# A change to a kernel

A Trainium2 kernel in Tile. Each change is traced through the code before it is run; then its result is given, and at the end why.

## The inputs

From the reference program:

~~~python
D_MODEL = 1024
BATCH = 1
SEQ = 512
DEPTH = 1
DEC_BATCH = 1
DEC_SEQ = 64
PAST_LEN = 256
CHUNK = 64
N_META = 16
Q_BLOCK = 128
EPS = 1e-6
NEG_INF = -1e30
A_HEADS = 8
A_HEAD_DIM = 64
A_V_DIM = 2 * A_HEAD_DIM
A_QK_WIDTH = A_HEADS * 2 * A_HEAD_DIM
A_V_WIDTH = A_HEADS * A_V_DIM
A_SCALE = A_HEAD_DIM ** -0.5
N_BUCKETS = 32
MAX_DISTANCE = 128
B_HEADS = 8
B_HEAD_DIM = 128
B_WIDTH = B_HEADS * B_HEAD_DIM
B_SCALE = B_HEAD_DIM ** -0.5
CONV_WIDTH = 4
GDN_BLOCK = 64
D_FF = 4 * D_MODEL
OFF_KA = A_QK_WIDTH
OFF_VA = OFF_KA + A_QK_WIDTH
OFF_B = OFF_VA + A_V_WIDTH
OFF_Z = OFF_B + 3 * B_WIDTH
OFF_BETA = OFF_Z + B_WIDTH
OFF_ALPHA = OFF_BETA + B_HEADS
OFF_GA = OFF_ALPHA + B_HEADS
OFF_GB = OFF_GA + D_MODEL
N_IN = OFF_GB + D_MODEL
SPLITS = (OFF_KA, OFF_VA, OFF_B, OFF_Z, OFF_BETA, OFF_ALPHA, OFF_GA, OFF_GB)
kernel_name = "hybrid_diffattn_gdn_stream_step"
~~~

The reference program's inputs, by name, type and shape:

~~~text
x_prompt: float32 [1, 512, 1024]
x_sample: float32 [1, 64, 1024]
cache_attn_k: float32 [1, 1, 256, 8, 128]
cache_attn_v: float32 [1, 1, 256, 8, 128]
state_gdn: float32 [1, 1, 8, 128, 128]
state_conv: float32 [1, 1, 3, 3072]
meta_tokens: float32 [16, 1024]
rel_bias: float32 [32, 8]
norm1: float32 [1, 1024]
w_in: float32 [1, 1024, 9232]
b_gate: float32 [1, 2, 1024]
q_norm: float32 [1, 64]
k_norm: float32 [1, 64]
lambda_q1: float32 [1, 64]
lambda_k1: float32 [1, 64]
lambda_q2: float32 [1, 64]
lambda_k2: float32 [1, 64]
sub_norm: float32 [1, 128]
conv_w: float32 [1, 4, 3072]
A_log: float32 [1, 8]
dt_bias: float32 [1, 8]
gdn_norm: float32 [1, 128]
w_br_a: float32 [1, 1024, 1024]
w_br_b: float32 [1, 1024, 1024]
w_out: float32 [1, 1024, 1024]
norm2: float32 [1, 1024]
w_up: float32 [1, 1024, 4096]
w_down: float32 [1, 4096, 1024]
~~~

## The kernel

This version passes the check below. Parts that the changes do not touch are left out, as marked.

~~~python
from collections import deque
from contextlib import ExitStack
import concourse.bass as bass
import concourse.tile as tile
from concourse import mybir
from concourse._compat import with_exitstack
F32 = mybir.dt.float32
F32R = mybir.dt.float32r
I32 = mybir.dt.int32
AF = mybir.ActivationFunctionType
ALU = mybir.AluOpType
AX = mybir.AxisListType
PSUM = bass.MemoryType.PSUM
DRAM = bass.MemoryType.DRAM
P = 128
KC = 8
D = 1024
T = 592
TP = 528
H = 8
TILES = [(0, 80), (80, 128), (208, 128), (336, 128), (464, 128)]
NT = 5
SPLIT = 336
HALVES = ((0, SPLIT), (SPLIT, T))
N0, TQ = 16, 576
QHALVES = ((0, 288), (288, 576))
QTILES = [(0, 128), (128, 128), (256, 128), (384, 128), (512, 64)]
OFF_QA, OFF_KA, OFF_VA, OFF_B, OFF_Z, OFF_BA, OFF_GA, OFF_GB = 0, 1024, 2048, 3072, 6144, 7168, 7184, 8208
EPS = 1e-6
A_SCALE = 64 ** -0.5
B_SCALE = 128 ** -0.5
LAM0 = 0.2
NB = 32
BVW = 720
NEG = -1e30
PG = 3
QUANTUM = 8
AHEAD, BACKLOG, BANK = -600, 6000, 0
SC = 3
WT = 2
HELD = 3
MASKED = -32768.0
THR = [0, 1, 2, 3, 4, 5, 6, 7, 8, 12, 16, 23, 32, 46, 64, 91]
class Pace:
    FIX = {"PE": 20, "DVE": 65, "ACT": 180, "POOL": 110, "SP": 450, "SW": 1000}
    def __init__(self):
        self.t = dict.fromkeys(self.FIX, 0.0)
        self.uses = {}
        self.ready = 0.0
        self.dma = 0.0
        self.stores = []
    @staticmethod
    def region(x):
        x = x if hasattr(x, "ap") else x[:]
        (s0, n0), rest = x.ap[0], x.ap[1:]
        n = sum(abs(s) * (c - 1) for s, c in rest) + 1
        if x.space == DRAM or s0 == 0:
            return x.tensor.name, (0, 1, x.offset, x.offset + s0 * (n0 - 1) + n)
        p, f = divmod(x.offset, s0)
        return x.tensor.name, (p, p + n0, f, f + n)
    def free(self, x):
        return max([u[2] for u in self.uses.get(self.region(x[:])[0], [])], default=0.0)
    def store(self, queue, dst, src):
        k, r = self.region(src)
        self.stores.append((self.after(k, r, "", False), (k, self.region(dst)[0]), lambda: queue.dma_start(dst, src)))
    def flush(self, now=1e30, key=None):
        go = [s for s in self.stores if key in s[1] or key is None and s[0] <= now]
        self.stores = [s for s in self.stores if s not in go]
        for s in go:
            s[2]()
    def fresh(self, x, t):
        self.uses[self.region(x[:])[0]] = [((0, P, 0, 1 << 30), "", t, True)]
    def after(self, key, r, eng, write):
        t = 0.0
        for q, e, end, w in self.uses.get(key, ()):
            if (write or w) and q[0] < r[1] and r[0] < q[1] and q[2] < r[3] and r[2] < q[3]:
                t = max(t, end + (0 if e == eng else 60))
        return t
    def use(self, key, r, eng, end, write):
        old = self.uses.get(key, [])
        if write:
            old = [u for u in old if not (r[0] <= u[0][0] and u[0][1] <= r[1] and r[2] <= u[0][2] and u[0][3] <= r[3])]
        self.uses[key] = old[-40:] + [(r, eng, end, write)]
    def cost(self, eng, op, out, ins):
        n = 1
        for d in (ins[0] if op == "tensor_reduce" else out).shape[1:]:
            n *= d
        if eng == "PE":
            a, b = (13, 0.87) if op == "transpose" else (18, 1.65) if ins[0].dtype == F32 else (5, 0.42)
        elif eng == "ACT":
            a, b = 60, 0.9
        elif eng == "DVE":
            a, b = 70, 0.55 if op in ("tensor_copy", "tensor_scalar", "memset") else 1.05
        else:
            a, b = 110, {"scalar_tensor_tensor": 1.37, "tensor_tensor": 2.1, "tensor_scalar": 0.92, "memset": 0.83}.get(op, 3.4)
        return a + b * n
    def note(self, eng, op, a, kw):
        aps = [x for x in list(a) + list(kw.values()) if hasattr(x, "shape")]
        outs = [kw["accum_out"]] if "accum_out" in kw else []
        if op == "tensor_tensor_reduce":
            outs.append(a[-1])
        out, ins = aps[0], [x for x in aps[1:] if all(x is not o for o in outs)]
        outs.append(out)
        dma = op == "dma_start"
        refs = [(*self.region(x), False) for x in ins if x.space != DRAM or "dram" not in x.tensor.name]
        refs += [(*self.region(x), True) for x in outs]
        begin = max([self.t[eng]] + [self.after(k, r, eng, w) for k, r, w in refs])
        if dma:
            self.t[eng] = begin + (60 if eng == "ACT" else self.FIX[eng])
            n = 4
            for d in out.shape:
                n *= d
            self.dma = max(self.dma, begin + 1250) + n / 360
            end = self.dma + 900
        else:
            end = self.t[eng] = begin + self.cost(eng, op, out, ins)
            if eng in ("DVE", "POOL"):
                end += 100
        for k, r, w in refs:
            self.use(k, r, "" if dma else eng, end, w)
        if not (dma and out.space == DRAM):
            self.ready = max(self.ready, end)
class Engine:
    def __init__(self, pace, eng, name):
        self.pace, self.eng, self.nm = pace, eng, name
    def __getattr__(self, op):
        f = getattr(self.eng, op)
        def call(*a, **kw):
            if op == "dma_start":
                self.pace.flush(key=self.pace.region(a[1])[0])
            r = f(*a, **kw)
            self.pace.note("SW" if op == "dma_start" and self.nm == "POOL" else self.nm, op, a, kw)
            return r
        return call
class Chain:
    def __init__(self, gen):
        self.gen, self.ready, self.done = gen, 0.0, False
class Tags:
    def __init__(self, pace, pl, **bufs):
        self.pace, self.pl, self.bufs, self.ring = pace, pl, bufs, {}
    def when(self, tag, n):
        ring, m = self.ring.get(tag, ()), self.bufs.get(tag, 1)
        return max([self.pace.free(x) for x in list(ring)[:max(0, len(ring) + n - m)]], default=0.0)
    def tile(self, shape, dtype, name, tag):
        n = self.bufs.get(tag, 1)
        x = self.pl.tile(shape, dtype, name=name, tag=tag, bufs=n)
        ring = self.ring.setdefault(tag, deque())
        if len(ring) == n:
            old = ring.popleft()
            self.pace.flush(key=self.pace.region(old[:])[0])
            self.pace.fresh(x, self.pace.free(old))
        ring.append(x)
        return x
class Task:
    def __init__(self, nm, src, c0, body, need=None):
        self.nm, self.src, self.c0, self.body, self.last = nm, src, c0, body, None
        self.need = need or (lambda: True)
@with_exitstack
def stream_step_kernel(
    ctx: ExitStack,
    tc: tile.TileContext,
    consts: bass.AP,
    onehot: bass.AP,
    x_prompt, x_sample, cache_k, cache_v, state_gdn, state_conv, meta, rel_bias,
    norm1, w_in, b_gate, q_norm, k_norm, lq1, lk1, lq2, lk2, sub_norm,
    conv_w, a_log, dt_bias, gdn_norm, w_br_a, w_br_b, w_out, norm2, w_up, w_down,
    y_prompt, y_sample, k_prompt, v_prompt, gdn_prompt, conv_prompt,
    k_sample, v_sample, gdn_sample, conv_sample,
):
    nc = tc.nc
    pace = Pace()
    V, S, G, TE, Q = (Engine(pace, e, n) for e, n in ((nc.vector, "DVE"), (nc.scalar, "ACT"), (nc.gpsimd, "POOL"),
                                                      (nc.tensor, "PE"), (nc.sync, "SP")))
    ctx.enter_context(tc.manual_schedule())
    def pool(name, side="left", **kw):
        return tc.tile_pool(name=name, bufs=1, side=side, reuse_waits="tile", **kw)
    dp = ctx.enter_context(tc.tile_pool(name="dram", bufs=1, space=DRAM))
    pg = Tags(pace, ctx.enter_context(tc.tile_pool(name="pg", bufs=1, space=PSUM)), pg=PG)
    pt = Tags(pace, ctx.enter_context(tc.tile_pool(name="pt", bufs=1, space=PSUM)), pt=8 - PG)
    cp = ctx.enter_context(pool("const"))
    wp = Tags(pace, ctx.enter_context(pool("weights")), wh=2, wl=2, wr0=1, wr4=1)
    gp = Tags(pace, ctx.enter_context(pool("gates")), gth=3, st=3)
    def bank(name):
        return pt.tile([P, 512], F32, name=name, tag="pt")
    def flat(ap, offset, dims):
        return bass.AP(tensor=ap.tensor, offset=ap.offset + offset, ap=dims)
    small_n = [0]
    def small(pl, n, tag):
        small_n[0] += 1
        return pl.tile([P, n], F32, name=f"{tag}{small_n[0]}", tag=tag)
    def rsqrt(pl, ss, n, scale, eps, rows=P, tag="rs", out=None):
        v, t = (small(pl, n, tag + x) for x in "vt")
        y = small(pl, n, tag + "y") if out is None else out
        v_, y_, t_ = v[:rows], y[:rows], t[:rows]
        V.tensor_scalar(v_, ss, scale, eps, ALU.mult, ALU.add)
        V.tensor_scalar(y_.bitcast(I32), v_.bitcast(I32), -0.5, 1597463007.0, ALU.mult, ALU.add)
        rsqrt_steps(v_, y_, t_)
        return y
    def rsqrt_steps(v_, y_, t_):
        k = 0.375
        V.scalar_tensor_tensor(t_, y_, -1.0, v_, ALU.mult, ALU.mult)
        V.tensor_tensor(t_, t_, y_, ALU.mult)
        V.scalar_tensor_tensor(t_, t_, 10.0 / 3, t_, ALU.add, ALU.mult)
        V.scalar_tensor_tensor(y_, t_, 5.0, y_, ALU.add, ALU.mult)
        V.scalar_tensor_tensor(t_, y_, -0.5 * k ** 3, v_, ALU.mult, ALU.mult)
        V.tensor_tensor(t_, t_, y_, ALU.mult)
        V.scalar_tensor_tensor(y_, t_, 1.5 * k, y_, ALU.add, ALU.mult)
    def split(hi, lo, src):
        S.copy(hi, src)
        V.tensor_tensor(lo, src, hi.bitcast(F32), ALU.subtract)
    def store(dst, src):
        pace.store(Q, dst, src)
    def copy(out, x):
        (S.copy if pace.t["ACT"] <= pace.t["DVE"] else V.tensor_copy)(out, x)
    def VG(out, n):
        return V if max(pace.t["DVE"], pace.t["PE"]) + 1.05 * n <= max(pace.t["POOL"], pace.t["PE"]) + out * n else G
    chains, done = [], set()
    def has(*names):
        return lambda: all(n in done for n in names)
    def stream(tasks):
        raw, wts = {}, {}
        def load(i, k):
            if i < len(tasks) and tasks[i].src is not None:
                t = tasks[i]
                def go():
                    raw[i, k] = wp.tile([P, 4, 256], F32, name=f"wr_{t.nm}{k}", tag=f"wr{k}")
                    (Q if "start" in done else S).dma_start(
                        raw[i, k], t.src[k * P:(k + 4) * P, t.c0:t.c0 + 256].rearrange("(k p) n -> p k n", p=P))
                pace.stores.append((wp.when(f"wr{k}", 1), ((i, k),), go))
                if "start" not in done:
                    pace.flush(key=(i, k))
        def split_hi(i, k):
            pace.flush(key=(i, k))
            if (i, k) in raw:
                if k == 0:
                    wts[i] = [wp.tile([P, KC, 256], F32R, name=f"{x}_{tasks[i].nm}", tag=x) for x in ("wh", "wl")]
                S.copy(wts[i][0][:, k:k + 4], raw[i, k])
        def split_lo(i, k):
            if (i, k) in raw:
                hi, lo = (x[:, k:k + 4] for x in wts[i])
                VG(2.1, 1024).tensor_tensor(lo, raw.pop((i, k)), hi.bitcast(F32), ALU.subtract)
# ... lines 242 to 264 left out
    def drive(until):
        idle = 0
        while not until():
# ... lines 268 to 273 left out
            for c in list(chains):
                now = pace.t["PE"]
                if c.ready > now + AHEAD or max(pace.t[e] for e in ("DVE", "ACT", "POOL")) > now + BACKLOG:
                    continue
                pace.ready = 0.0
# ... lines 279 to 284 left out
    def feat(xh, xl, nm, evac, m=P, ms=(0, P), halves=QHALVES, after="start"):
        def body(w):
# ... lines 287 to 289 left out
            for h, (a, b) in parts:
                while len(full) == PG:
                    yield False
                ps = pg.tile([P, 512], F32, name=f"pg_{nm}{h}{a}", tag="pg")
# ... lines 294 to 306 left out
    def tok(xh, xl, nm, evac):
        def body(w):
            for t, (c0, n_) in enumerate(TILES):
                ps = pg.tile([P, 512], F32, name=f"pg_{nm}{t}", tag="pg")
                n = 0
                for kc in range(KC):
                    for xx, ww in ((xh, w[0]), (xl, w[0]), (xh, w[1])):
                        TE.matmul(ps[:n_, :256], xx[:, kc, c0:c0 + n_], ww[:, kc, :], start=n == 0, stop=n == 3 * KC - 1)
                        n += 1
                        if n % QUANTUM == 0 and n < 3 * KC:
                            yield
                evac(t, n_, ps[:n_, :256])
                yield
        return body
    cst = cp.tile([P, 3 * P], F32, name="cst")
    ident = cst[:, 0:128]
    UP = (cst[:, 128:256], cst[:, 256:384])
    identr = cp.tile([P, P], F32R, name="identr")
    onesr = cp.tile([P, P], F32R, name="onesr")
    lowr = cp.tile([P, 2, P], F32R, name="lowr")
    nmr = cp.tile([P, 2, P], F32R, name="nmr")
    kn_bc = cp.tile([P, 64], F32, name="kn_bc")
    vec1 = cp.tile([P, 120], F32, name="vec1")
    vec2 = cp.tile([P, 75], F32, name="vec2")
# ... lines 331 to 334 left out
    bgh = cp.tile([P, 16], F32, name="bgh")
    lam = cp.tile([P, 1], F32, name="lam")
    g_t = cp.tile([P, NT, 8], F32, name="g_t")
    beta_t = cp.tile([P, NT, 8], F32, name="beta_t")
    gh_t = cp.tile([P, NT, 8], F32R, name="gh_t")
    gl_t = cp.tile([P, NT, 8], F32R, name="gl_t")
    kdec = cp.tile([P, NT, 8], F32, name="kdec")
    egl = cp.tile([P, NT + 1, 8], F32, name="egl")
    rn = cp.tile([P, 4, 2, NT, 4], F32, name="rn")
    cs_t = cp.tile([P, 2, 72], F32, name="cs_t")
    bv_d = dp.tile([H, BVW], F32, name="bv_d")
    bias_d = dp.tile([H, P, BVW], F32, name="bias_d")
    th_d = [[dp.tile([P, TQ], F32, name=f"th_d{i}{j}") for j in range(KC)] for i in range(2)]
    qkv_d = [[dp.tile([P, 640 if i == 2 else T], F32, name=f"qkv_d{i}{j}") for j in range(4)] for i in range(3)]
    at_d = [dp.tile([H, P, NT, P], F32, name=f"at_d{i}") for i in range(3)]
    z_d, oa_d, mb_d = ([dp.tile([P, TQ], F32, name=f"{nm}{j}") for j in range(KC)] for nm in ("z_d", "oa_d", "mb_d"))
    ob_d = dp.tile([H, P, T], F32, name="ob_d")
    m_d = [dp.tile([4, 20, 32, 32], F32, name=f"m_d{i}") for i in range(2)]
    yi_d = [dp.tile([80, 1024], F32, name=f"yi_d{i}") for i in range(2)]
    hp_cm = pool("hidden")
    hp = hp_cm.__enter__()
    hh = hp.tile([P, KC, T], F32R, name="hh")
    hl = hp.tile([P, KC, T], F32R, name="hl")
    hq, lq = (x[:, :, N0:T] for x in (hh, hl))
    ob = [x[:, :, 0:TQ] for x in (hh, hl)]
    def load_x(pl, t, nm):
        xt = pl.tile([P, D], F32, name=f"x_{nm}{t}", tag="xt")
        if t == 0:
            Q.dma_start(xt[0:16], meta)
            Q.dma_start(xt[16:80], x_prompt[0, 0:64])
        elif t < 4:
            Q.dma_start(xt, x_prompt[0, 128 * t - 64:128 * t + 64])
        else:
            Q.dma_start(xt[0:64], x_prompt[0, 448:512])
            Q.dma_start(xt[64:128], x_sample[0])
        return xt
    def begin(sp):
        n1_bc = sp.tile([P, D], F32, name="n1_bc", tag="n1")
        ss = sp.tile([P, NT], F32, name="ss", tag="ss")
        v1 = sp.tile([P, P], F32, name="v1", tag="v1")
        v2 = sp.tile([P, P], F32, name="v2", tag="v2")
# ... lines 376 to 392 left out
        def square(t):
            n = TILES[t][1]
            jk = sp.tile([P, D], F32, name=f"jk{t}", tag="jk")
            S.activation(jk[:n], xts[t][:n], AF.Square, accum_out=ss[:n, t:t + 1])
            xns[t] = sp.tile([P, D], F32, name=f"xn{t}", tag="xn")
            G.tensor_tensor(xns[t][:n], xts[t][:n], n1_bc[:n], ALU.mult)
        def scale(t, r):
            n = TILES[t][1]
            V.tensor_scalar(xns[t][:n], xns[t][:n], r[:n], None, ALU.mult)
        def turn(t):
            c0, n = TILES[t]
            for q in range(2):
                pv = bank(f"pxt{t}{q}").rearrange("p (k c) -> p k c", k=4)
                for k in range(4):
                    TE.transpose(pv[:, k, :n], xns[t][:n, (4 * q + k) * P:(4 * q + k + 1) * P], ident[:n, :n])
                split(hh[:, 4 * q:4 * q + 4, c0:c0 + n], hl[:, 4 * q:4 * q + 4, c0:c0 + n], pv[:, :, :n])
# ... lines 409 to 435 left out
    def ba_load(sp):
        raw = sp.tile([P, KC, 16], F32, name="ba_r", tag="a2")
        ba.extend([sp.tile([P, KC, 16], F32R, name=f"ba_{x}", tag=f"ba{x}") for x in "hl"])
        G.dma_start(raw, w_in[0][:, OFF_BA:OFF_BA + 16].rearrange("(k p) n -> p k n", p=P))
        split(ba[0], ba[1], raw)
    def prepare(sp):
        low, half = (sp.tile([P, 2, P], F32, name=x, tag="a2") for x in ("low", "half"))
        bc = sp.tile([P, 16], F32, name="bc", tag="bc")
        lam_bc = sp.tile([P, 256], F32, name="lam_bc", tag="a2")
# ... lines 445 to 457 left out
        sms = sp.tile([P, 9, NT, 16], F32, name="sms", tag="L")
# ... lines 459 to 486 left out
        V.scalar_tensor_tensor(pl, pl, 1.0, s1, ALU.add, ALU.mult)
        V.tensor_scalar(av, av, 0.0, None, ALU.max)
        V.scalar_tensor_tensor(pl, pl, 2.0, av, ALU.mult, ALU.add)
        V.scalar_tensor_tensor(g_t, pl, -1.0, nea[:, None, :].to_broadcast([P, NT, 8]), ALU.mult, ALU.mult)
# ... lines 491 to 503 left out
        lp = sp.tile([P, 2, 64], F32, name="lp", tag="lp")
# ... lines 505 to 512 left out
        rb = sp.tile([NB, H], F32, name="rb", tag="rb")
        oh = sp.tile([NB, BVW], F32, name="oh", tag="L")
        bvs = sp.tile([H, BVW], F32, name="bvs", tag="Yb")
# ... lines 516 to 525 left out
        hide = sp.tile([64, 4, 64], F32, name="hide", tag="hide")
# ... lines 527 to 531 left out
    PIECES = (((0, TP, 0), (TP, T, 3)), ((0, 80, 0), (128, 576, -48), (576, 640, -45)))
    def conv_silu(i, pre, ch, dst, nm, padded):
        while i > 1 and f"cv{i - 2}" not in done:
            yield
        cv = db.tile([P, 595], F32, name=f"cv_{nm}", tag="cv")
# ... lines 537 to 557 left out
    def finish_convs(n):
        while len(convs) > n:
            for _ in convs.popleft().gen:
                pass
    def new_qkv(g, part):
        return db.tile([P, 4, 640 if part == 2 else T], F32, name=f"{'qkv'[part]}T{g}", tag=f"{'qkv'[part]}T")
    def delta_tasks(g):
        out = []
        for part, c in ((1, 0), (1, 1), (0, 0), (0, 1), (2, 0), (2, 1)):
            def evac(h, ps, a, b, part=part, c=c):
# ... lines 568 to 570 left out
                if a == 0:
                    finish_convs(1 + 2 * g)
                    pl, tag = (gp, "gth") if g and h else (db, "pre")
                    pre = qkv[nm] = pl.tile([P, 598], F32, name=f"pre_{nm}", tag=tag)
# ... lines 575 to 589 left out
    def delta(g):
# ... lines 591 to 602 left out
        ktok = [db.tile([P, 4, P], F32, name=f"ktok{g}{t}", tag="ktok") for t in range(NT)]
        intra = [db.tile([P, 4, P], F32, name=f"intra{g}{t}", tag="intra") for t in range(NT)]
        M = db.tile([P, NT, 4, P], F32, name=f"M{g}", tag="M")
# ... lines 606 to 609 left out
        for s in range(NT + 1):
# ... lines 611 to 616 left out
            if s:
                t, n = s - 1, TILES[s - 1][1]
                for i in range(8):
                    jk = db.tile([P, P], F32, name=f"djk{g}{t}{i}", tag="djk")
# ... lines 621 to 638 left out
        for s in range(NT + 2):
# ... lines 640 to 646 left out
            if 0 <= t1 < NT:
# ... lines 648 to 663 left out
                decs[t1], egs[t1] = (db.tile([P, 4, P], F32, name=f"{x}{g}{t1}", tag="a2") for x in ("dec", "eg"))
# ... lines 665 to 672 left out
            if s < NT:
# ... lines 674 to 676 left out
                gus[s] = [db.tile([P, 4, P], F32R, name=f"gu{g}{s}{i}", tag="a2") for i in range(2)]
# ... lines 678 to 686 left out
        L = db.tile([P, 1024], F32, name=f"L{g}", tag="L")
        Yb = db.tile([P, 1024], F32, name=f"Yb{g}", tag="Yb")
# ... lines 689 to 696 left out
        for c in range(31, 0, -1):
            w = 32 - c
            tmp = db.tile([P, 256], F32, name=f"itmp{g}{c}", tag="itmp")
# ... lines 700 to 705 left out
        yd, ydT, zt = (db.tile([P, 20, 32], F32, name=f"{x}{g}", tag=x) for x in ("yd", "ydT", "zt"))
# ... lines 707 to 709 left out
        yT64 = db.tile([64, 20, 64], F32, name=f"yT64{g}", tag="yT64")
# ... lines 711 to 742 left out
        z2 = db.tile([P, 16, 64], F32, name=f"z2{g}", tag="L")
# ... lines 744 to 759 left out
        a2 = lambda nm: db.tile([P, 4, P], F32, name=f"{nm}{g}", tag="a2")
        oss = small(db, 20, "oss")
        G.memset(oss, 1.0)
        Sp = None
        for t, (c0, n) in enumerate(TILES):
# ... lines 765 to 767 left out
            if t == 0:
                R = vtok[0]
            else:
# ... lines 771 to 777 left out
                R = a2(f"R{t}")
# ... lines 779 to 811 left out
            for h in range(4):
                jk = db.tile([P, P], F32, name=f"ojk{g}{t}{h}", tag="djk")
                S.activation(jk[:n], po[:n, h], AF.Square, accum_out=oss[:n, 4 * t + h:4 * t + h + 1])
            if t == 4:
                Sf = a2("Sf")
# ... lines 817 to 827 left out
        V.tensor_tensor(c2, c1, c1, ALU.mult)
        V.tensor_tensor(c2, c2, oss, ALU.mult)
        r = rsqrt(db, c2, 20, 1.0 / P, EPS, tag="or")
        V.scalar_tensor_tensor(c1, c1, 0.5, r, ALU.mult, ALU.mult)
# ... lines 832 to 846 left out
    def conv_out():
        while not has(*[f"d{g}{x}{j}" for g in range(2) for x in range(3) for j in range(4)])():
            yield
        ps = bank("pcs")
        for s in range(2):
            TE.transpose(ps[:72, s * P:s * P + P], cs_t[:, s], ident)
        yield
        for s, dst in ((0, conv_prompt), (1, conv_sample)):
            o = db.tile([72, P], F32, name=f"cso{s}", tag="cso")
            V.tensor_copy(o, ps[:72, s * P:s * P + P])
            store(dst[0, 0].rearrange("r (c p) -> (r c) p", p=P), o)
    gts = {}
    def gate_tasks(which, off, cs):
        out = []
        for c in cs:
            def evac(h, ps, a, b, c=c):
                j = 2 * c + h
                if a == 0:
                    gts["g"] = gp.tile([P, TQ], F32, name=f"gt{which}{j}", tag="gth")
                th = gts["g"]
                S.activation(th[:, a:b], ps, AF.Tanh, bias=bgh[:, which * 8 + j:which * 8 + j + 1], scale=0.5)
                if b == TQ:
                    store(th_d[which][j], th)
            out.append(Task(f"g{which}{c}", w_in[0], off + c * 256, feat(hq, lq, f"g{which}{c}", evac)))
        return out
    def z_tasks(cs):
        out = []
        for c in cs:
            def evac(h, ps, a, b, c=c):
                j = 2 * c + h
                if a == 0:
                    finish_convs(0)
                    gts["z"] = gp.tile([P, TQ], F32, name=f"zt{j}", tag="gth")
                th = gts["z"]
                S.activation(th[:, a:b], ps, AF.Tanh, scale=0.5)
                V.scalar_tensor_tensor(th[:, a:b], th[:, a:b], 1.0, ps, ALU.add, ALU.mult)
                if b == TQ:
                    store(z_d[j], th)
                    done.add(f"z{c}")
            out.append(Task(f"z{c}", w_in[0], OFF_Z + c * 256, feat(hq, lq, f"z{c}", evac)))
        return out
    heads = {}
    def attn_tasks(p):
        def evac(i):
            def f(t, n, ps):
                x = gp.tile([P, 256], F32, name=f"st{p}{i}{t}", tag="st")
                S.copy(x[:n], ps)
                xv = x.rearrange("t (h d) -> t h d", h=2)
                store(at_d[i][2 * p:2 * p + 2, :n, t].rearrange("h t d -> t h d"), xv[:n])
                if i < 2:
                    jk = gp.tile([P, 256], F32, name=f"sq{p}{i}{t}", tag="sq")
                    S.activation(jk[:n], ps, AF.Square)
                    V.tensor_reduce(rn[:n, p, i, t], jk[:n].rearrange("t (m d) -> t m d", d=64), AX.X, ALU.add)
                else:
                    rows_out(p, t, n, xv, v_prompt, v_sample)
                if t == NT - 1:
                    if i == 1:
                        r = rn[:, p].rearrange("t i a m -> t (i a m)")
                        rsqrt(gp, r, 40, 1.0 / 64, EPS, tag="ar", out=r)
                    done.add(f"{'qkv'[i]}{p}")
            return f
        return [Task(f"a{p}{i}", w_in[0], off + p * 256, tok(hh, hl, f"a{p}{i}", evac(i)))
                for i, off in enumerate((OFF_QA, OFF_KA, OFF_VA))]
    def rows_out(p, t, n, x, dst_p, dst_s):
        c0, hs = TILES[t][0], slice(2 * p, 2 * p + 2)
        m = min(n, TP - c0)
        store(dst_p[0, 0, c0:c0 + m, hs], x[:m])
        if m < n:
            store(dst_s[0, 0, :, hs], x[m:n])
    UNITS = [(16, 128, 144), (144, 128, 272), (272, 128, 400), (400, 128, 528), (TP, 64, 320)]
    NU = 5
    def attend_prep(hd):
        p, h = divmod(hd, 2)
        while not has(f"q{p}", f"k{p}", f"v{p}", *[f"set{hd - 2}"] * (hd > 1), *[f"oa{hd - 3}"] * (hd > 2))():
            yield
        q, k, v = x = [ab_.tile([P, NT, P], F32, name=f"{'qkv'[i]}{hd}", tag="qk" if i < 2 else "v") for i in range(3)]
        for i in (1, 0, 2):
            if i < 2:
                G.memset(x[i][64:P, 0], 0.0)
            Q.dma_start(x[i][0:80, 0], at_d[i][hd, 0:80, 0])
            Q.dma_start(x[i][:, 1:NT], at_d[i][hd, :, 1:NT])
        past = ab_.tile([P, 2, 2, P], F32, name=f"past{hd}", tag="past")
        for i, src in enumerate((cache_k, cache_v)):
            Q.dma_start(past[:, i], src[0, 0, :, hd].rearrange("(c r) d -> r c d", r=P))
        yield
        for i in (1, 0):
            xv = x[i].rearrange("p t (m d) -> p t m d", d=64)
            G.tensor_tensor(xv, xv, rn[:, p, i, :, 2 * h:2 * h + 2, None].to_broadcast([P, NT, 2, 64]), ALU.mult)
        kv = k.rearrange("p t (m d) -> p (t m) d", d=64)
        G.tensor_tensor(kv, kv, kn_bc[:, None, :].to_broadcast([P, 10, 64]), ALU.mult)
        store(k_prompt[0, 0, 0:80, hd], k[0:80, 0])
        store(k_prompt[0, 0, 80:464, hd].rearrange("(t r) d -> r t d", r=P), k[:, 1:4])
        store(k_prompt[0, 0, 464:528, hd], k[0:64, 4])
        store(k_sample[0, 0, :, hd], k[64:128, 4])
        yield
        while hd > 1 and f"sc{NU * (hd - 1) - 1}" not in done:
            yield
        bias = ab_.tile([P, T], F32, name=f"bias{hd}", tag="bias")
        Q.dma_start(bias, flat(bias_d[hd], P - 1, [[BVW - 1, P], [1, T]]))
        qT = [ab_.tile([P, T], F32R, name=f"aqT{hd}{i}", tag=f"aqT{i}") for i in range(2)]
        kT = [ab_.tile([P, TP + 320], F32R, name=f"akT{hd}{i}", tag=f"akT{i}") for i in range(2)]
        osb = ab_.tile([P, NU, P], F32, name=f"osb{hd}", tag="osb")
        oss = ab_.tile([P, NU], F32, name=f"oss{hd}", tag="aoss")
        G.memset(oss, 1.0)
        heads[hd] = (bias, qT, kT, v, past, osb, oss)
        ps = bank(f"ptk{hd}0")
        for t in range(4):
            c0, n = TILES[t]
            TE.transpose(ps[:, c0:c0 + n], k[:n, t], ident[:n, :n])
        split(kT[0][:, 0:464], kT[1][:, 0:464], ps[:, 0:464])
        ps = bank(f"ptk{hd}1")
        TE.transpose(ps[:, 0:384].rearrange("p (a b) -> p a b", b=64)[:, 0:6:5], k[:, 4], ident)
        for c in range(2):
            TE.transpose(ps[:, 64 + c * P:192 + c * P], past[:, 0, c], ident)
        split(kT[0][:, 464:848], kT[1][:, 464:848], ps[:, 0:384])
        yield
        for ts in ((0, 1, 2, 3), (4,)):
            ps = bank(f"ptq{hd}{ts[0]}")
            b0 = TILES[ts[0]][0]
            for t in ts:
                c0, n = TILES[t]
                TE.transpose(ps[:, c0 - b0:c0 - b0 + n], q[:n, t], ident[:n, :n])
            w = c0 + n - b0
            dh, dl = (d[:, b0:b0 + w] for d in qT)
            S.activation(dh, ps[:, :w], AF.Copy, scale=qn_col)
            V.scalar_tensor_tensor(dl, ps[:, :w], qn_col, dh.bitcast(F32), ALU.mult, ALU.subtract)
        done.add(f"set{hd}")
    def attend():
        def scores(un):
            hd, u = un["hu"]
            bias, qT, kT = heads[hd][0:3]
            q0, n, nk = UNITS[u]
            un["ps"] = []
            for m in range(2):
                r0 = 64 * m
                segs = ((0, 264), (264, 528)) if u == 3 else ((0, nk),)
                k0 = TP if u == 4 else 0
                for si, (a, b) in enumerate(segs):
                    ps = bank(f"psc{hd}{u}{m}{si}")
                    for i, (qq, kk) in enumerate(((0, 0), (0, 1), (1, 0))):
                        TE.matmul(ps[:n, 0:b - a], qT[qq][r0:r0 + 64, q0:q0 + n], kT[kk][r0:r0 + 64, k0 + a:k0 + b],
                                  start=i == 0, stop=i == 2)
                    un["ps"].append((m, si, a, b, len(segs), ps))
        def soft(un):
            hd, u = un["hu"]
            bias = heads[hd][0]
            q0, n, nk = UNITS[u]
            sc = un["sc"] = ab_.tile([P, 2, TP], F32, name=f"sc{hd}{u}", tag="sc")
            mx = un["mx"] = ab_.tile([P, 6], F32, name=f"mx{hd}{u}", tag="mx")
            boff = 464 - (q0 if u < 4 else 256)
            for m, si, a, b, ns, ps in un["ps"]:
                V.tensor_tensor_reduce(sc[:n, m, a:b], ps[:n, :b - a], bias[:n, boff + a:boff + b], 1.0, 3.0e38,
                                       ALU.add, ALU.min, mx[:n, 2 * m + si:2 * m + si + 1])
                if si == ns - 1:
                    if ns == 2:
                        V.tensor_tensor(mx[:n, 2 * m:2 * m + 1], mx[:n, 2 * m:2 * m + 1], mx[:n, 2 * m + 1:2 * m + 2], ALU.min)
                    S.activation(sc[:n, m, :nk], sc[:n, m, :nk], AF.Exp, bias=mx[:n, 2 * m:2 * m + 1], scale=-1.0,
                                 accum_out=mx[:n, 4 + m:5 + m])
        def combine(un):
            u = un["hu"][1]
            q0, n, nk = UNITS[u]
            sc, mx = un["sc"], un["mx"]
            V.reciprocal(mx[:n, 0:2], mx[:n, 4:6])
            V.scalar_tensor_tensor(mx[:n, 2:3], mx[:n, 4:5], mx[:n, 1:2], lam[:n], ALU.mult, ALU.mult)
            V.scalar_tensor_tensor(sc[:n, 0, :nk], sc[:n, 1, :nk], mx[:n, 2:3], sc[:n, 0, :nk], ALU.mult, ALU.add)
        def turn(un):
            hd, u = un["hu"]
            q0, n, nk = UNITS[u]
            v, past = heads[hd][3:5]
            if u < 4:
                kbs = [(0, 128, (0, 80), v[0:80, 0])]
                kbs += [(80 + 128 * j, 128, (0, 128), v[:, 1 + j]) for j in range(u)]
                kbs.append((80 + 128 * u, 64, (0, 64), v[0:64, 1 + u]))
            else:
                kbs = [(0, 128, (0, 128), past[:, 1, 0]), (128, 128, (0, 128), past[:, 1, 1]),
                       (192, 128, (64, 128), v[64:128, 4])]
            un["kbs"] = kbs
            wT = un["wT"] = ab_.tile([P, 5, P], F32, name=f"wT{hd}{u}", tag="wT")
            for gr in (range(min(4, len(kbs))), range(4, len(kbs))):
                if gr:
                    ps = bank(f"pwT{hd}{u}{gr[0]}").rearrange("p (j q) -> p j q", j=4)
                    for j in gr:
                        k0, w, _, _ = kbs[j]
                        TE.transpose(ps[:w, j - gr[0], :n], un["sc"][:n, 0, k0:k0 + w], ident[:n, :n])
                    m = sum(kbs[j][1] == 128 for j in gr)
                    if m:
                        copy(wT[:, gr[0]:gr[0] + m, :n], ps[:, 0:m, :n])
                    if m < len(gr):
                        copy(wT[0:64, gr[0] + m, :n], ps[0:64, m, :n])
        def values(un):
            hd, u = un["hu"]
            osb, oss = heads[hd][5:]
            q0, n, nk = UNITS[u]
            kbs, wT = un["kbs"], un["wT"]
            po = bank(f"ppo{hd}{u}")
            for j, (k0, w, (ra, rb_), vv) in enumerate(kbs):
                TE.matmul(po[:n, 0:128], wT[ra:rb_, j, :n], vv, start=j == 0, stop=j == len(kbs) - 1, skip_group_check=True)
            S.activation(osb[:n, u], po[:n, 0:128], AF.Copy, scale=un["mx"][:n, 0:1])
            jk = ab_.tile([P, P], F32, name=f"ajk{hd}{u}", tag="ajk")
            S.activation(jk[:n], osb[:n, u], AF.Square, accum_out=oss[:n, u:u + 1])
        def finish(hd):
            osb, oss = heads[hd][5:]
            r = rsqrt(ab_, oss, NU, 1.0 / P, EPS, tag="aor")
            V.tensor_scalar(r, r, 1.0 - LAM0, None, ALU.mult)
            yield
            for u, (q0, n, _) in enumerate(UNITS):
                V.tensor_scalar(osb[:n, u], osb[:n, u], r[:n, u:u + 1], None, ALU.mult)
            yield
            oaT = ab_.tile([P, TQ], F32, name=f"oaT{hd}", tag="oaT")
            for us in ((0, 1, 2, 3), (4,)):
                ps = bank(f"pot{hd}{us[0]}")
                b0 = QTILES[us[0]][0]
                for u in us:
                    q0, n = QTILES[u]
                    TE.transpose(ps[:, q0 - b0:q0 - b0 + n], osb[:n, u], ident[:n, :n])
                w = q0 + n - b0
                S.activation(oaT[:, b0:b0 + w], ps[:, :w], AF.Copy, scale=sub_col)
            store(oa_d[hd], oaT)
            done.add(f"oa{hd}")
        def unit(i):
            un = {"hu": divmod(i, NU)}
            hd, u = un["hu"]
            before = [f"set{hd}"] + [f"sc{i - 1}"] * (i > 0) + [f"wT{i - SC}"] * (i >= SC)
            while not has(*before)() or pt.when("pt", 4 if u == 3 else 2) > pace.t["PE"] + BANK:
                yield
            scores(un)
            soft(un)
            done.add(f"sc{i}")
            yield
            combine(un)
            yield
            while i >= WT and f"unit{i - WT}" not in done:
                yield
            turn(un)
            done.add(f"wT{i}")
            yield
            values(un)
            done.add(f"unit{i}")
            if u == NU - 1:
                chains.append(Chain(finish(hd)))
        return [Chain(unit(i)) for i in range(NU * H)]
    def load_ob():
        while not has("delta0", "delta1", *[f"z{c}" for c in range(4)])():
            yield
        obs = []
        for j in range(KC):
            obs.append(ab_.tile([P, TQ], F32, name=f"ma{j}", tag="ob"))
            b = ab_.tile([P, TQ], F32, name=f"mb{j}", tag="oz")
            Q.dma_start(obs[j], ob_d[j][:, N0:T])
            Q.dma_start(b, z_d[j])
            yield
            G.tensor_tensor(obs[j], obs[j], b, ALU.mult)
            yield
        while "hidden" not in done:
            yield
        for j in range(KC):
            split(ob[0][:, j], ob[1][:, j], obs[j])
        done.add("ob")
    def br_b_tasks():
        out = []
        for c in range(4):
            def evac(h, ps, a, b, c=c):
                j = 2 * c + h
                if a == 0:
                    gts["b"] = gp.tile([P, TQ], F32, name=f"thb{j}", tag="gth")
                    Q.dma_start(gts["b"], th_d[1][j])
                th = gts["b"]
                V.scalar_tensor_tensor(th[:, a:b], th[:, a:b], 1.0, ps, ALU.add, ALU.mult)
                if b == TQ:
                    store(mb_d[j], th)
            def body(w, c=c, evac=evac):
                yield from feat(ob[0], ob[1], f"bb{c}", evac)(w)
                if c == 3:
                    done.add("br_b")
            out.append(Task(f"bb{c}", w_br_b[0], c * 256, body, has("ob") if c < HELD else has("merge")))
        return out
    def br_a_tasks():
        out = []
        for c in range(4):
            def evac(h, ps, a, b, c=c):
                j = 2 * c + h
                if a == 0:
                    gts["a"] = [gp.tile([P, TQ], F32, name=f"{nm}{j}", tag="gth") for nm in ("tha", "mbr")]
                    Q.dma_start(gts["a"][0], th_d[0][j])
                    Q.dma_start(gts["a"][1], mb_d[j])
                th, mb = gts["a"]
                V.scalar_tensor_tensor(th[:, a:b], th[:, a:b], 1.0, ps, ALU.add, ALU.mult)
                if b == TQ:
                    V.tensor_tensor(th, th, mb, ALU.add)
                    split(late["mxh"][j], late["mxl"][j], th)
            def body(w, c=c, evac=evac):
                yield from feat(late["oh"], late["ol"], f"ba{c}", evac)(w)
                if c == 3:
                    done.add("br_a")
            out.append(Task(f"ba{c}", w_br_a[0], c * 256, body, has("oa")))
        return out
    late = {}
    def load_oa():
        for j in range(KC):
            a = mg.tile([P, TQ], F32, name=f"oa{j}", tag="oa")
            Q.dma_start(a, oa_d[j])
            yield
            split(late["oh"][j], late["ol"][j], a)
        done.add("oa")
    def residual():
        x1 = late["x1"]
        for t, (c0, n) in enumerate(QTILES):
            xt = mg.tile([P, D], F32, name=f"x_r{t}", tag="xt")
            Q.dma_start(xt[:n], x_prompt[0, c0:c0 + n] if t < 4 else x_sample[0])
            yield
            for q in range(2):
                pv = bank(f"pxr{t}{q}").rearrange("p (k c) -> p k c", k=4)
                for k in range(4):
                    TE.transpose(pv[:, k, :n], xt[:n, (4 * q + k) * P:(4 * q + k + 1) * P], ident[:n, :n])
                S.copy(x1[:, 4 * q:4 * q + 4, c0:c0 + n], pv[:, :, :n])
                yield
        done.add("resid")
    def out_tasks():
        out = []
        for c in range(4):
            def evac(h, ps, a, b, c=c):
                j = 2 * c + h
                x1 = late["x1"]
                V.scalar_tensor_tensor(x1[:, j, a:b], ps, 0.5, x1[:, j, a:b], ALU.mult, ALU.add)
                if b == TQ:
                    chains.append(Chain(norm2_part(j)))
            def body(w, c=c, evac=evac):
                yield from feat(late["mxh"], late["mxl"], f"o{c}", evac)(w)
                if c == 3:
                    done.add("out")
            out.append(Task(f"o{c}", w_out[0], c * 256, body, has("tail")))
        return out
    def norm2_part(j):
        x1, h2h, h2l = late["x1"], late["h2h"][j], late["h2l"][j]
        S.activation(h2h, x1[:, j], AF.Copy, scale=n2_col(j))
        V.scalar_tensor_tensor(h2l, x1[:, j], n2_col(j), h2h.bitcast(F32), ALU.mult, ALU.subtract)
        while j and f"sq{j - 1}" not in done:
            yield
        if j == 0:
            late["sq"] = rp.tile([P, TQ], F32, name="sqa", tag="sqa")
            S.activation(late["sq"], x1[:, j], AF.Square)
        else:
            sq = rp.tile([P, TQ], F32, name=f"sq2{j}", tag="sq2")
            S.activation(sq, x1[:, j], AF.Square)
            yield
            (V if j == KC - 1 else VG(2.1, TQ)).tensor_tensor(late["sq"], late["sq"], sq, ALU.add)
        done.add(f"sq{j}")
        if j == KC - 1:
            done.add("h2")
            chains.insert(0, Chain(token_norm()))
    def token_norm():
        yield pace.free(late["sq"])
        ps = bank("pss")
        for t, (c0, n) in enumerate(QTILES):
            TE.matmul(ps[:n, t:t + 1], late["sq"][:, c0:c0 + n], onesr[:, 0:1].bitcast(F32), start=True, stop=True)
        ss = small(rp, NT, "n2s")
        V.memset(ss, 1.0)
        yield
        V.tensor_copy(ss[:, 0:4], ps[:, 0:4])
        V.tensor_copy(ss[:64, 4:5], ps[:64, 4:5])
        r = rsqrt(rp, ss, NT, 1.0 / D, EPS, tag="n2")
        yield
        for ts in ((0, 1, 2, 3), (4,)):
            ps = bank(f"prs{ts[0]}")
            b0 = QTILES[ts[0]][0]
            for t in ts:
                c0, n = QTILES[t]
                dg = rp.tile([P, P], F32, name=f"dg{t}", tag="dg")
                V.tensor_scalar(dg[:n, :n], ident[:n, :n], r[:n, t:t + 1], None, ALU.mult)
                TE.matmul(ps[:, c0 - b0:c0 - b0 + n], onesr[:n, :].bitcast(F32), dg[:n, :n], start=True, stop=True)
            S.copy(late["rstd2"][:, b0:c0 + n], ps[:, :c0 + n - b0])
        done.add("norm2")
    uh, ul = {}, {}
    def up_task(i):
        def evac(h, ps, a, b):
            j = 2 * i + h
            if a == 0:
                uh[j] = ml.tile([P, TQ], F32R, name=f"uh{j}", tag="uh", bufs=10)
                ul[j] = ml.tile([P, TQ], F32R, name=f"ul{j}", tag="ul", bufs=10)
                gts["u"] = gp.tile([P, TQ], F32, name=f"ur{j}", tag="gth")
            r = gts["u"]
            V.scalar_tensor_tensor(r[:, a:b], ps, 0.0, late["rstd2"][:, a:b], ALU.max, ALU.mult)
            S.activation(r[:, a:b], r[:, a:b], AF.Square)
            split(uh[j][:, a:b], ul[j][:, a:b], r[:, a:b])
        def body(w):
            yield from feat(late["h2h"], late["h2l"], f"u{i}", evac, after="mlp")(w)
        return Task(f"u{i}", w_up[0], i * 256, body, has("h2") if i == 0 else None)
    def down_tasks(qd):
        out = []
        for c in range(4):
            def evac(h, ps, a, b, c=c):
                j = 2 * c + h
                x1 = late["x1"]
                V.tensor_tensor(x1[:, j, a:b], x1[:, j, a:b], ps, ALU.add)
                if qd == 3 and h == 1 and b == TQ:
                    chains.append(Chain(write_y(c)))
            def body(w, c=c, evac=evac):
                ks = range(8 * qd, 8 * qd + 8)
                yield from feat([uh[k] for k in ks], [ul[k] for k in ks], f"dn{qd}{c}", evac)(w)
            out.append(Task(f"dn{qd}{c}", w_down[0][qd * 1024:(qd + 1) * 1024], c * 256, body))
        return out
    def write_y(c):
# ... lines 1249 to 1251 left out
        for t, (c0, n) in enumerate(QTILES):
# ... lines 1253 to 1255 left out
            o = ml.tile([P, 256], F32, name=f"yo{t}{c}", tag="yo", bufs=10)
# ... lines 1257 to 1261 left out
    def ba_body(w):
        baT.append(db.tile([16, T], F32, name="baT", tag="yd"))
        def evac(h, ps, a, b):
            S.copy(baT[0][:, a:b], ps)
            if b == T:
                done.add("ba")
        yield from feat(hh, hl, "ba", evac, m=16, ms=(0,), halves=HALVES)(ba)
    first, second = delta_tasks(0), delta_tasks(1)
    attn = [t for p in range(4) for t in attn_tasks(p)]
# ... lines 1271 to 1290 left out
    with pool("attn", side="right") as at_:
        ab_ = Tags(pace, at_, qk=4, v=3, past=3, sc=SC, mx=6, wT=WT, ob=8, oz=2, aoss=3, bias=2, osb=3,
                   aqT0=2, aqT1=2, akT0=2, akT1=2)
        done.add("attn")
        chains += [Chain(attend_prep(hd)) for hd in range(H)] + attend() + [Chain(load_ob())]
        drive(lambda: "ob" in done and not chains)
    with pool("mix", side="right") as mp:
        for nm in ("mxh", "mxl"):
            late[nm] = [mp.tile([P, TQ], F32R, name=f"{nm}{j}", tag=f"{nm}{j}") for j in range(KC)]
        with pool("merge", side="right") as mg_:
            mg = Tags(pace, mg_, oa=2, xt=1)
            for nm in ("oh", "ol"):
                late[nm] = [mg.tile([P, TQ], F32R, name=f"{nm}{j}", tag=f"{nm}{j}") for j in range(KC)]
# ... lines 1304 to 1308 left out
            late["x1"] = xp.tile([P, KC, TQ], F32, name="x1")
            late["rstd2"] = xp.tile([P, TQ], F32, name="rstd2")
            late["h2h"] = [xp.tile([P, TQ], F32R, name=f"h2h{j}") for j in range(KC)]
            late["h2l"] = [xp.tile([P, TQ], F32R, name=f"h2l{j}") for j in range(KC)]
# ... lines 1313 to 1321 left out
_INS = ['x_prompt', 'x_sample', 'cache_attn_k', 'cache_attn_v', 'state_gdn', 'state_conv', 'meta_tokens', 'rel_bias',
        'norm1', 'w_in', 'b_gate', 'q_norm', 'k_norm', 'lambda_q1', 'lambda_k1', 'lambda_q2', 'lambda_k2', 'sub_norm',
        'conv_w', 'A_log', 'dt_bias', 'gdn_norm', 'w_br_a', 'w_br_b', 'w_out', 'norm2', 'w_up', 'w_down']
_OUTS = [((1, 512, 1024), 'float32'), ((1, 64, 1024), 'float32'), ((1, 1, 528, 8, 128), 'float32'),
# ... lines 1326 to 1342 left out
def kernel(**inputs):
# ... lines 1344 to 1351 left out
    for name, a in [("consts", cst), ("onehot", oh)] + [(n, inputs[n]) for n in _INS]:
        a = _np.ascontiguousarray(a)
        arrays[f"in_{name}_dram"] = a
        args.append(nc.dram_tensor(f"in_{name}_dram", a.shape, _mybir.dt.from_np(a.dtype), kind="ExternalInput").ap())
    for i, (shape, dtype) in enumerate(_OUTS):
        dt = _mybir.dt.from_np(_np.dtype(dtype))
        args.append(nc.dram_tensor(f"out_{i}_dram", shape, dt, kind="ExternalOutput").ap())
# ... lines 1359 to 1363 left out
~~~

## The check

Each version is built for the chip and then run in the instruction-level simulator with its race detector on. The run must end, and the outputs must be finite and agree with the reference within bounds. A version can fail by a data race, a semaphore race, a deadlock, NaN or inf, wrong values, a read of memory that it has not written, or a refusal by the build. The simulator fills memory that was never written with NaN and refuses most reads of bytes that still belong to an earlier tile. Tile gives a tile its slot at its first write; tiles of one tag take their slots in the order in which the code first writes them, while other ready work may be reordered; a deadlock over slots is found when the kernel is built.

## Change 1, to the kernel above

~~~diff
--- before.py
+++ after.py
@@ -36,7 +36,7 @@
 PG = 3
 QUANTUM = 8
 AHEAD, BACKLOG, BANK = -600, 6000, 0
-SC = 3
+SC = 5
 WT = 2
 HELD = 3
 MASKED = -32768.0
~~~

### Trace

1. The diff has one hunk, `SC = 3` to `SC = 5`. It touches the `sc` tag count in `ab_ = Tags(pace, at_, ..., sc=SC, mx=6, wT=WT, ...)` and the emission guard `[f"wT{i - SC}"] * (i >= SC)` in `unit(i)`. The counts `mx=6` and `WT = 2`, every shape and every PSUM tag stay.

2. Space for `sc`: a tile `[P, 2, TP]` F32 is 2·528·4 = 4224 bytes, so two more slots add 8448. Other attn tags: qk 10240, v 7680, past 6144, mx 192, wT 5120, ob 18432, oz 4608, aoss 96, bias 4736, osb 7680, aqT 9472, akT 13568, ajk 512, the three aor tags 96, oaT 2304. With sc at 21120 the pool is 112000.

3. Left side during attn: weights 32768 + 8192 = 40960; gates about 7200 + 3072 + 1024 + 320 = 11616; hidden 2·18944 = 37888, still needed because `ob` views hh and hl; const about 7968 in printed lines. Sum 98432, total 210432 against about 208 KiB (the Trainium skill, "SBUF — State Buffer"). About 2560 bytes remain, with some `_constants` style column lines and lines 1271 to 1290 left out. The printed lines show a fit, though a narrow one.

4. Reuse of `sc`: is the old tile finished when `soft(i)` allocates? `soft(5)` needs a slot of one of sc0 to sc4, the oldest of which is sc0. The last reader of sc0 is the transpose in `turn(0)`, after which `done.add(f"wT{i}")` runs, and unit 5 waits for `wT0`. For i = 20 it waits for `wT15`, for i = 39 for `wT34`. The guard follows the count, so `sc` closes.

5. Reuse of `wT`: `while i >= WT and f"unit{i - WT}" not in done` stands before `turn`, and `unit{i-2}` is added after `values`. Unchanged and closed. PSUM banks: each bank is written and its readers are emitted within one step of a chain, so deeper score lookahead leaves no reader behind a later reuse.

6. Reuse of `mx`: `soft(i)` allocates `mx` with six slots, so mx(i) needs one of the six tiles before it released, the oldest of which is mx(i-6). The last reader of mx(i-6) is `S.activation(osb[:n, u], po..., scale=un["mx"][:n, 0:1])` in `values(i-6)`, one yield after `turn(i-6)`. Does a guard put `values(i-6)` before `soft(i)`?

7. Old value: soft(6) needs wT3, turn(3) needs unit1, and soft(5) before it needed only wT2, hence unit0. Therefore unit0 is done before mx6. In general unit(i-5) is done, which is newer than needed.

8. New value: soft(6) needs `sc5` and `wT1`. `turn(1)` has `i >= WT` false and waits for no unit. soft(5) needed `wT0` only. So mx6 can be emitted with values(0) still pending. Middle trip, i = 20: wT15 requires unit13, and the oldest of the six tiles before mx20 is mx14; unit14 is not required. Last, i = 39: wT34 requires unit32, while the oldest of the six tiles before mx39 is mx33. Each guard is one unit short.

9. Can that order arise? After `turn(i-6)` its chain must pass `c.ready > now + AHEAD` with AHEAD = -600, so it idles until PE time is 600 past its copies. Meanwhile `turn(i-5)` needs only unit(i-7), and its combined `sc` may long be ready. It adds `wT{i-5}`, and the later chain i may emit scores once two or four banks are free. WT = 2 explicitly allows two turned units without values. The inner scheduling of `drive` is partly left out, so the exact pass is not provable; greedy score emission over 40 units makes it likely at least once.

10. Result of that order: the first write of mx(i) needs the release of mx(i-6), which depends on all its accessors, including the ACT read emitted later. The kernel uses `tc.manual_schedule()`. `values(i-6)` on ACT stands behind `soft(i)`'s Exp, which reads mx(i) written by DVE, and DVE waits for the release. That is a cycle: DVE waits for ACT's later copy, and ACT waits at the Exp for DVE.

11. Head buffers: aqT, akT and bias are guarded by `sc{NU * (hd - 1) - 1}`, and v, past and osb by `oa{hd - 3}`; neither uses SC. These close.

12. Weighing: the `mx` slot cycle is the leading fault, dependent on emission order; the narrow space total is second. If the units never stretch six deep, the version would pass. The forecast is a deadlock over `mx` slots found at build.

Verdict before the run: it deadlocks (chance of passing: 36 in 100).

### Result

The version deadlocked.

~~~text
DeadlockException: Deadlock detected!
Tile mx11_7388 (needed by I-7389, InstCustomDveAnt from kernel.py::131) is waiting for a slot of tag 'mx' of pool 'attn' (bufs=6); all of that tag's slots are held by mx00_7194, mx01_7208, mx02_7222, mx03_7302, mx04_7344, mx10_7374.
Tile ppo01_7436 (needed by I-7437, InstMatmult from kernel.py::131) is waiting for a slot of tag 'pt' of pool 'pt' (bufs=5); all of that tag's slots are held by ppo00_7430, psc1100_7379, psc1110_7383, ptk20_7417, ptk21_7424.
If the tiles on a line above must be live at the same time, raise bufs= for their tag or give some of them another tag.
  line 1359, in kernel: with _tile.TileContext(nc) as tc:
~~~

## Trying a fix

Steps 8 and 10 found it: `mx11` is unit 6, its six holders `mx00` to `mx10` are units 0 to 5, and `ppo00`, whose copy reads `mx00`, stands later at 7430. A repair must supply `SC + WT` slots, seven here.

~~~diff
--- before.py
+++ after.py
@@ -1290,5 +1290,5 @@
         drive(lambda: not chains and has("delta0", "delta1")())
     with pool("attn", side="right") as at_:
-        ab_ = Tags(pace, at_, qk=4, v=3, past=3, sc=SC, mx=6, wT=WT, ob=8, oz=2, aoss=3, bias=2, osb=3,
+        ab_ = Tags(pace, at_, qk=4, v=3, past=3, sc=SC, mx=SC + WT, wT=WT, ob=8, oz=2, aoss=3, bias=2, osb=3,
                    aqT0=2, aqT1=2, akT0=2, akT1=2)
         done.add("attn")
~~~

Before `soft(i)`, `wT{i - SC}` is done, and that turn needed `unit{i - SC - WT}`. With seven slots, only the six `mx` tiles before that of unit i can still have a last reader to be emitted, so a slot can come free. The cost is 32 bytes against roughly 2560 estimated free. The remaining risks are that left-out space, and a changed emission order reaching the single-slot tags of `finish`. Both look smaller than the gain. Chance of passing: 85 in 100.

The patched version passed the check.

The run confirms that `mx=SC + WT` closes the slot cycle and that the pool still fits with one more 32-byte slot; it was not run on a chip. The patch cures the fault for the check: `SC = 5` stays whole and no order is added. It gives up only those 32 bytes. The try's sentence that a repair must supply `SC + WT` slots is too strict: with six slots, a guard before `scores(un)` that also waits for `unit{i - 6}` would put the last read of the old `mx` tile before the new first write, at the price of an added order; that was not run. The 2560 bytes named in the forecast remain an estimate.

## Why change 1 failed

The rule comes from the message: a tile waits until its tag has a free slot. The order comes from the code: `soft(i)` follows `wT{i - SC}`, and that turn follows `unit{i - SC - WT}`, so a tag that `soft` writes first and `values` reads last is covered by these guards alone only with at least `SC + WT` slots. The tag `wT` is also read last in `values`, but `turn` writes it first behind its own guard, so `WT` slots suffice for it.

Before the change that sum was five against `mx=6`, so the lookahead guard protected `mx` without naming it. With `SC = 5` it is seven.

On a chip. The build stops while the instructions are being ordered, so no program exists and nothing reaches a chip.

On a chip. The build stops while the instructions are being ordered, so no program exists and nothing reaches a chip.

The trace in hindsight. The forecast of the trace was right. Steps 6 to 8 decided it, with the exact first trip: `mx6` against a pending `values(0)`, and step 10 gave the reason why the wait never ends. The guard is indeed one short: it ensures unit i-7 where i-6 is needed, and in the patched version i-7 is enough.

Step 5 says "each bank is written and its readers are emitted within one step"; that is false of `bank("pss")` and `bank("pcs")`, which have a yield between, and of the `pg` tiles in `tok`, which yields between its matmuls, though true of the attention banks printed.

Step 9 left the order open because `drive` is partly left out; the first result settles that it occurs. The sums of step 3 (98432, 210432) recount correctly. The patched version keeps all five `sc` slots, adds 32 bytes for `mx` and passes, so the space, step 12's second worry, suffices.

To carry over. When a lookahead constant that sizes one tag also sits in an emission guard, recount every other tag the same chain allocates at a fixed count, such as `mx=6`. For each, check that the last reader of the slot's old tile is emitted before the new first write, or at least does not itself wait behind that write.
